# Sequence block with delta-rule mixing, product-key experts and sparse attention

A Trainium2 kernel in Tile, and a series of changes to it. Each change is traced through the code, then its result is given.

Weights stream through `advance`: four `raw` slots are filled on the sync queue, ScalarE takes a sum of squares for a power-of-two scale, and each unit of kind `split` becomes a high and a low F16 part in an `sp` or `usp` tile, which `mm3` multiplies in three matmuls. `select` picks the top product keys; for 384 tokens `gate_chunk` stores gates to `gd` in DRAM, and for the other 128 tokens the indices go to `rowi`. The second stage walks `stage2`: `gelu` tiles are loaded or computed by `expert_down`, `combine` turns a pair into `cexp` tiles, and `expert_up` adds the product to the residual. Meanwhile `tick` paces 256 indirect row fetches through the `ring` slots. Semaphores and slot waits are generated from the accesses of each tile, so order rests mainly on data dependences, slot releases, the order of first writes within a tag and the `issue_after` edges.

## The inputs

The reference program's inputs, by name, type and shape:

~~~text
x: float32 [1, 512, 1024]
mix_norm_w: float32 [1, 1024]
w_in: float32 [1, 1024, 6672]
pool_w: float32 [1, 4, 128, 128]
pool_scale: float32 [1, 512]
conv_w: float32 [1, 4, 3072]
a_log: float32 [1, 8]
dt_bias: float32 [1, 8]
dn_norm_w: float32 [1, 128]
w_pool_up: float32 [1, 512, 1024]
w_dn_up: float32 [1, 1024, 1024]
w_mix_out: float32 [1, 1024, 1024]
ffn_norm_w: float32 [1, 1024]
peer_w_query: float32 [1, 1024, 2048]
peer_keys_1: float32 [1, 8, 128, 128]
peer_keys_2: float32 [1, 8, 128, 128]
peer_down: float32 [1, 16384, 1024]
peer_up: float32 [1, 16384, 1024]
final_norm_w: float32 [1024]
c_2: float32 [1, 1024]
w_ada_2: float32 [1, 1024, 3072]
b_ada_2: float32 [1, 3072]
g_pre_2: float32 [1, 1024]
g_post_2: float32 [1, 1024]
w_in_2: float32 [1, 1024, 5144]
pe_cmp_k_2: float32 [1, 32, 64]
pe_cmp_v_2: float32 [1, 32, 64]
w_cmp_k1_2: float32 [1, 2048, 256]
w_cmp_k2_2: float32 [1, 256, 64]
w_cmp_v1_2: float32 [1, 2048, 256]
w_cmp_v2_2: float32 [1, 256, 64]
w_o_nsa_2: float32 [1, 512, 1024]
w_o_swa_2: float32 [1, 512, 1024]
w_out_2: float32 [1, 1024, 1024]
sinks_2: float32 [1, 8]
~~~

## The kernel

This version passes the check below. Parts that the changes do not touch are left out, as marked.

~~~python
from contextlib import ExitStack
import numpy as np
import concourse.bass as bass
import concourse.tile as tile
from concourse import mybir
from concourse._compat import with_exitstack
F32 = mybir.dt.float32
F16 = mybir.dt.float16
BF16 = mybir.dt.bfloat16
I32 = mybir.dt.int32
U32 = mybir.dt.uint32
AF = mybir.ActivationFunctionType
ALU = mybir.AluOpType
AX = mybir.AxisListType
PSUM = bass.MemoryType.PSUM
DRAM = bass.MemoryType.DRAM
P = 128
S = 512
D = 1024
KD = 8
NH = 8
NCH = 4
EPS = 1e-6
NEG = -1e30
PAIRS = [(a, b) for a in range(16) for b in range(16) if (a + 1) * (b + 1) <= 16]
GSC = 16384.0
NPAIR = len(PAIRS)
FIRST = [16, 24, 29, 33, 36, 38, 40, 42, 43, 44, 45, 46, 47, 48, 49, 1000]
PAIR_ROWS = [(0, 1, 16), (1, 1, 8), (2, 1, 5), (3, 1, 4), (4, 1, 3), (5, 3, 2), (8, 8, 1)]
PC = {}
# ... lines 31 to 36 left out
NPC = _n
# ... lines 38 to 51 left out
def shape_constants():
    p = np.arange(P)
    c1 = np.zeros((P, NC1), np.float32)
    def put(c, t, name, v):
        o, w = t[name]
        v = np.asarray(v, np.float32)
        c[: v.shape[0], o:o + w] = v.reshape(v.shape[0], w)
# ... lines 59 to 86 left out
    put(c2, C2, "qs", 0.125 / slopes[np.arange(4)[None] + 4 * (p[:, None] // 64)])
    step = np.append(np.diff([0] + FIRST)[:15], 0)
    c3 = np.concatenate([np.repeat(v, 8) for v in (np.array(FIRST), step, np.arange(16))] + [np.repeat(np.arange(P), 2)])
    return c1, c2, np.broadcast_to(c3[None], (P, c3.size)).astype(np.float16)
R1 = 20
TD = 384
RING = 4
SPB = 3
GB = 3
PLAN = "D s1 D g0 D g1 D g2 D g3 D s2 D g4 D g5 D g6 D g7 D s3 g8 D g9 g10 D g11"
QD = (0, 1, 1, 1, 1, 1, 1, 1)
SL3 = 40
DEC = 17
GS, GJ, GT = (0,) * 8 + (1, 1, 1, 1), 200, (0, 0)
K0 = 6.0
URGENT = {"d1": (0, 0), "d": (50, 50), "u": (50, 50)}
TK = (1.9, 1.1, 0.9, 0.5, 0.8)
@with_exitstack
def tile_model(ctx: ExitStack, tc: tile.TileContext, A, out, dbg=None, stop=None):
    nc = tc.nc
    dbg = dbg or {}
    def dump(name, ap):
        if name in dbg:
            nc.sync.dma_start(dbg[name], ap)
    V, G, T = nc.vector, nc.gpsimd, nc.tensor
    side = [V]
    act = nc.scalar.activation
    cp = ctx.enter_context(tc.tile_pool(name="consts", bufs=1))
    res = ctx.enter_context(tc.tile_pool(name="resid", bufs=1))
    xp = ctx.enter_context(tc.tile_pool(name="xparts", bufs=1))
    smp = ctx.enter_context(tc.tile_pool(name="small", bufs=2))
    wp = ctx.enter_context(tc.tile_pool(name="wstream", bufs=1))
    banks = {}
    def psum_pools(stack, **sizes):
        banks.clear()
        for name, bufs in sizes.items():
            banks[name] = stack.enter_context(tc.tile_pool(name="ps" + name, bufs=bufs, space=PSUM))
    ps1 = ExitStack()
    psum_pools(ps1, pm=3, pa=4, pt=1)
    drp = ctx.enter_context(tc.tile_pool(name="dram", bufs=1, space=DRAM))
    phase = ExitStack()
    pools = {}
    def slab(name, shape=(P, 512), dt=F32):
        if pools["s"] is None:
            return pools["x"].tile([P, D], F32, tag="ring", name=name, bufs=RING)[:, :512]
        return pools["s"].tile(list(shape), dt, tag="slab", name=name)
    def ptile(name, shape, dt=F32):
        return pools["p"].tile(list(shape), dt, tag="p", name=name)
    def pm(name="pm", shape=(P, 512)):
        return banks["pm"].tile(list(shape), F32, tag="pm", name=name)
    def pa(name="pa", shape=(P, 512)):
        return banks["pa"].tile(list(shape), F32, tag="pa", name=name)
    hT = res.tile([P, KD, S], F32, name="hT")
    for i in range(4):
        nc.sync.dma_start(hT[:, 2 * i:2 * i + 2, :], A["xT"][:, 2 * i:2 * i + 2, :])
    pc = cp.tile([P, NPC], F32, name="pc")
    nc.scalar.dma_start(pc, A["pc"])
    c1 = cp.tile([P, NC1], F32, name="c1")
    nc.sync.dma_start(c1, A["c1"])
    c3 = cp.tile([P, 5 * P], F16, name="c3")
    def k1(name):
        o, w = C1[name]
        return c1[:, o:o + w]
    def pcol(name):
        o, w = PC[name]
        return pc[:, o:o + w]
# ... lines 153 to 156 left out
    epsc = cp.tile([P, 1], F32, name="epsc")
    V.memset(epsc, EPS)
    ones_b = cp.tile([P, P], BF16, name="ones_b")
    V.memset(ones_b, 1.0)
    sel3 = cp.tile([P, 8], BF16, name="sel3")
    V.tensor_copy(sel3, k1("sel3"))
    rows3 = cp.tile([P, S], BF16, name="rows3")
    V.memset(rows3, 0.0)
    rows3g = cp.tile([P, S], BF16, name="rows3g")
    V.memset(rows3g, 0.0)
    def pow2(ss, n, nm):
        sb = ss.bitcast(BF16)
        q = "pt" if "pt" in banks else "pm"
        ps = banks[q].tile([P, 1], F32, tag=q, name="ps_ss")
        for u in range(n):
            T.matmul(ps, ones_b, sb[:, 2 * u + 1:2 * u + 2], start=(u == 0), stop=(u == n - 1))
        mi = smp.tile([P, 1], I32, tag="mi", name="mi", bufs=4)
        V.tensor_scalar(mi, ps.bitcast(I32), 1, 0x7F800000, op0=ALU.logical_shift_right, op1=ALU.bitwise_and)
        sc = smp.tile([P, 2], I32, tag="sc" + nm, name="sc" + nm, bufs=(6 if nm == "w" else 1))
        V.tensor_scalar(sc[:, 0:1], mi, -1.0, float(204 << 23), op0=ALU.mult, op1=ALU.add)
        side[0].tensor_scalar(sc[:, 1:2], mi, 1.0, float(50 << 23), op0=ALU.mult, op1=ALU.add)
        f = sc.bitcast(F32)
        return f[:, 0:1], f[:, 1:2]
    seq, place = [], {}
    def plan(key, src, n, kind, group=None, usplit=False):
        place[key] = len(seq)
        seq.append(dict(key=key, src=src, n=n, kind=kind, group=group or key, usplit=usplit))
    plan("ab", A["w_ab"], 320, "split")
    for u in range(26):
        plan(("in", u), A["w_in"][u], 2048, "split")
        if u >= 14:
            plan(("ada", u - 14), A["w_ada"][u - 14], 2048, "raw")
    for u in range(2):
        plan(("pool_up", u), A["w_pool_up"][u], 2048, "split", group="pool_up")
    for u in range(4):
        plan(("dn_up", u), A["w_dn_up"][u], 2048, "split")
    for u in range(4):
        plan(("mix", u), A["w_mix_out"][u], 2048, "split")
    plan("keys", A["keys"], 2048, "raw")
    order, fresh = [], list(range(R1 // 2, 16))
    for i in range(R1 // 2):
        order.append(i)
        while fresh and len(order) * R1 < (i + 1) * 32:
            order.append(fresh.pop(0))
    early_ = lambda q: 2 * q < R1
    halves_ = lambda q: [("D", g, u) for g in (2 * q, 2 * q + 1) for u in range(2)]
    slots = [[[] for _ in range(4)] for _ in order]
    for i, q in enumerate(order):
        if i > 1 and not early_(q):
            free = [s for w in slots[i - 2:i - 1] for s in w]
            for j, x in enumerate(halves_(q)):
                free[j * len(free) // 4].append(x)
    stage2 = [("L", order[0])] + ([("L", order[1])] if early_(order[1]) else halves_(order[1])) + [("C", order[0])]
    for i, q in enumerate(order):
        if i + 1 < 16:
            stage2.append(("C", order[i + 1]))
        if i + 2 < 16 and early_(order[i + 2]):
            stage2.append(("L", order[i + 2]))
        for u in range(4):
            stage2 += [("U", q, u)] + slots[i][u]
    def plan_down(g, u):
        plan(("d", g, u), A["down"][g * 2 + u], 2048, "split")
    nd = 0
    for u in range(8):
        for g in range(nd, nd + QD[u]):
            plan_down(g, 0)
            plan_down(g, 1)
        nd += QD[u]
        plan(("q", u), A["w_query"][u], 2048, "split")
    for g in range(nd, R1):
        plan_down(g, 0)
        plan_down(g, 1)
    for x in stage2:
        if x[0] == "D":
            plan_down(*x[1:])
        elif x[0] == "U":
            q, u = x[1:]
            plan(("u", q, u), A["up"][q * 4 + u], 2048, "split", usplit=q != order[15] or u < 2)
    for u in range(2):
        plan(("nat", u), A["w_nat"][u], 4 * 408, "split", group="nat")
    for u in range(2):
        plan(("in2", u), A["w_in2"][u], 2048, "split")
    for src in range(2):
        plan(("in2", 2 + src), A["w_in2"][2 + src], 2048, "split")
    for u in range(4, 15):
        plan(("in2", u), A["w_in2"][u], 2048, "split")
    for u in range(2):
        plan(("nsa", u), A["w_o_nsa"][u], 2048, "split")
    for u in range(15, 19):
        plan(("in2", u), A["w_in2"][u], 2048, "split")
    for u in range(2):
        plan(("swa", u), A["w_o_swa"][u], 2048, "split")
    for u in range(4):
        plan(("out", u), A["w_out"][u], 2048, "split")
    members = {}
    for e in seq:
        members.setdefault(e["group"], []).append(e)
    at = {"load": 0, "stat": 0, "split": 0}
    LOAD, STAT, SPLIT = 3, 3, 1
    gstat, hold = {}, [place["nat", 0]]
    rq = {"t": -K0, "in": 0, "out": 0}
    def advance(i, loads=False, split=0):
        while at["load"] <= min(i + LOAD, len(seq) - 1):
            e = seq[at["load"]]
            e["raw"] = wp.tile([P, 2048], F32, tag="raw", name="raw", bufs=4)
            nc.sync.dma_start(e["raw"][:, :e["n"]], e["src"])
            at["load"] += 1
        if loads:
            return
        def stat():
            e = seq[at["stat"]]
            at["stat"] += 1
            if e["kind"] == "raw":
                return
            m = members[e["group"]]
            j = m.index(e)
            if j == 0:
                gstat[e["group"]] = smp.tile([P, 4], F32, tag="ss", name="ss", bufs=4)
            junk = wp.tile([P, 2048], BF16, tag="junk", name="junk", bufs=1)
            ss = gstat[e["group"]]
            act(junk[:, :e["n"]], e["raw"][:, :e["n"]], AF.Square, accum_out=ss[:, j:j + 1])
            if j == len(m) - 1:
                s, inv = pow2(ss, len(m), "w")
                for x in m:
                    x["s"], x["inv"] = s, inv
        def split_unit():
            e = seq[at["split"]]
            if e["kind"] != "raw":
                n = e["n"]
                if e["usplit"]:
                    sp = pools["2"].tile([P, 2, 2048], F16, tag="usp", name="usp", bufs=2)
                else:
                    sp = wp.tile([P, 2, 2048], F16, tag="sp", name="sp", bufs=SPB)
                act(sp[:, 0, :n], e["raw"][:, :n], AF.Copy, scale=e["s"])
                rq["lo"] = V.scalar_tensor_tensor(sp[:, 1, :n], e["raw"][:, :n], e["s"], sp[:, 0, :n],
                                                  op0=ALU.mult, op1=ALU.subtract)
                e["sp"] = sp
            at["split"] += 1
        def ahead(k):
            key = seq[at[k]]["key"]
            name = "d1" if key[0] == "d" and (key[1] < R1 or key[1] // 2 in order[1:2]) else key[0]
            p = URGENT.get(name, (0, 0))[k == "split"]
            return tc.high_priority(p) if p else ExitStack()
        while at["stat"] <= min(i + STAT, len(seq) - 1):
            with ahead("stat"):
                stat()
        while at["split"] <= min(i + (split or SPLIT), len(seq) - 1):
            if seq[at["split"]]["kind"] != "raw" and "s" not in seq[at["split"]] or at["split"] == hold[0]:
                break
            with ahead("split"):
                split_unit()
    def need(key):
        i = place[key]
        advance(i)
        e = seq[i]
        assert e["kind"] == "raw" or "sp" in e, key
        return e
    def raw(key):
        e = need(key)
        return e["raw"][:, :e["n"]]
    def descale(e, isx, k=1.0):
        d = smp.tile([P, 1], F32, tag="dsc", name="dsc", bufs=6)
        side[0].tensor_scalar(d, e["inv"], isx, k, op0=ALU.mult, op1=ALU.mult)
        return d
    def mm3(ps, wh, wl, xh, xl, start, stop):
        T.matmul(ps, wh, xh, start=start, stop=False)
        T.matmul(ps, wh, xl, start=False, stop=False)
        T.matmul(ps, wl, xh, start=False, stop=stop)
    def proj3(ps, e, o, x):
        w = e["sp"].rearrange("p a (c k m) -> p a c k m", c=2, k=KD)
        for k in range(KD):
            mm3(ps, w[:, 0, o, k], w[:, 1, o, k], x[k][0], x[k][1], k == 0, k == KD - 1)
    def norm_add(nm, x, w=None, eng=V):
        n = x.shape[-1]
        sq = slab("sq")[:, :n]
        act(sq, x, AF.Square, scale=1.0 if w is None else w)
        if "acc" in nm:
            eng.tensor_tensor(nm["acc"], nm["acc"], sq, op=ALU.add)
        else:
            nm["acc"] = sq
    def norm_cols(nm):
        nt = nm["acc"].shape[-1] // P
        ps = pa("ps_n", (P, 4))
        for i in range(nt):
            T.matmul(ps[:, i:i + 1], nm["acc"][:, i * P:i * P + P], ones[:, 0:1], start=True, stop=True)
        return ps[:, 0:nt]
    def rstd_cols(v):
        r = smp.tile([P, 4], F32, tag="rstd", name="rstd", bufs=6)[:, 0:v.shape[-1]]
        act(r, v, AF.Sqrt, bias=epsc, scale=1.0 / D)
        V.reciprocal(r, r)
        return r
    def cols_bcast(r):
        nt = r.shape[-1]
        ps = pa("ps_nb")
        for i in range(nt):
            T.matmul(ps[:, i * P:i * P + P], r[:, i:i + 1].to_broadcast([P, P]), ident, start=True, stop=True)
        return ps[:, 0:nt * P]
    def weight_bound(wcol, n, nm):
        jk = smp.tile([P, 16], F32, tag="wbj", name="wbj", bufs=1)
        ss = smp.tile([P, 4], F32, tag="wbs", name="wbs", bufs=1)
        V.scalar_tensor_tensor(jk[:, :n], wcol, 1.0, wcol, op0=ALU.mult, op1=ALU.mult, accum_out=ss[:, 0:1])
        return pow2(ss, 1, nm)
    def norm3_scale(wname, nm):
        w = pcol(wname)
        s, inv = weight_bound(w, 8, nm)
        sx = cp.tile([P, 3], F32, name="sx" + nm)
        V.tensor_scalar(sx[:, 0:1], s, 1.0 / 32.0, None, op0=ALU.mult)
        V.tensor_scalar(sx[:, 1:2], inv, 32.0, None, op0=ALU.mult)
        ws = cp.tile([P, 8], F32, name="ws" + nm)
        V.tensor_scalar(ws, w, sx[:, 0:1], None, op0=ALU.mult)
        return ws, sx[:, 1:2], (s, inv)
    def norm3(nm, sl, ws, each=None, pool=False):
        r = cols_bcast(rstd_cols(norm_cols(nm)))
        for k in range(KD):
            v = slab("nv")[:, :sl.stop - sl.start]
            V.scalar_tensor_tensor(v, xs[k][:, sl], ws[:, k:k + 1], r, op0=ALU.mult, op1=ALU.mult)
            if each is not None:
                each(k, v)
            nc.scalar.copy(xn[k][0][:, sl], v)
            (G if pool and k % 2 else V).tensor_tensor(xn[k][1][:, sl], v, xn[k][0][:, sl], op=ALU.subtract)
    def spread3(rows3, v):
        t = slab("sp_r")
        b = slab("sp_b", dt=BF16)
        V.tensor_copy(rows3[0:8], v)
        V.tensor_tensor(t[0:8], v, rows3[0:8], op=ALU.subtract)
        V.tensor_copy(b[0:8], t[0:8])
        V.tensor_copy(rows3[32:40], b[0:8])
        V.tensor_tensor(rows3[64:72], t[0:8], b[0:8], op=ALU.subtract)
    def row_bcast(ps, j):
        T.matmul(ps, sel3[0:96, j:j + 1].to_broadcast([96, P]), rows3[0:96], start=True, stop=True)
    xs = [hT[:, k, :] for k in range(KD)]
    xnp = [xp.tile([P, 2, S], F16, name=f"xn{k}") for k in range(KD)]
    xn = [(t[:, 0], t[:, 1]) for t in xnp]
    HA, HB = slice(0, 256), slice(256, 512)
    pools["s"] = phase.enter_context(tc.tile_pool(name="slab1", bufs=22))
    pools["q"] = phase.enter_context(tc.tile_pool(name="q8", bufs=6))
    q8 = lambda nm, shape=(P, NCH, 4, P), dt=F32: pools["q"].tile(list(shape), dt, tag="q8", name=nm)
# ... lines 394 to 400 left out
    def in_tile(ct):
        e = need(("in", ct // 2))
        ps = pm("ps_in")
        proj3(ps, e, ct % 2, xn)
        if "dsc" not in e:
            e["dsc"] = descale(e, isx)
        if ct % 2 and ct >= 28:
            modulation(ct // 2 - 14)
        return ps, e["dsc"]
# ... lines 410 to 417 left out
    def conv_silu(ps, dsc, c, o):
        cw = smp.tile([P, 4], F32, tag="cw", name="cw", bufs=4)
        V.tensor_scalar(cw, conv_w[:, c, :], dsc, None, op0=ALU.mult)
        y = slab("cv")
        V.tensor_scalar(y, ps, cw[:, 3:4], None, op0=ALU.mult)
        for s in (1, 2, 3):
            V.scalar_tensor_tensor(y[:, s:], ps[:, :S - s], cw[:, 3 - s:4 - s], y[:, s:],
                                   op0=ALU.mult, op1=ALU.add)
        act(o, y.rearrange("p (n m) -> p n m", n=NCH), AF.Silu)
    def delta_gen(half, q4, k4, v4_):
# ... lines 428 to 430 left out
        for n in range(NCH):
# ... lines 432 to 457 left out
            L = d2
# ... lines 459 to 483 left out
            for l in range(1, 7):
                lm = slab("lm")
                G.tensor_tensor(v4(lm), v4(L), lb(l), op=ALU.mult)
                px = pa("ps_x")
                for r in range(4):
                    T.matmul(px[:, R4(r)], lm[:, R4(r)], Rm[:, R4(r)], start=True, stop=True)
                x = slab("xinv")
                nc.scalar.copy(x, px)
                yield
                pr = pa("ps_r")
# ... lines 494 to 539 left out
    def decay():
# ... lines 541 to 551 left out
        ea = smp.tile([P, 1], F32, name="ea")
# ... lines 553 to 560 left out
        cols = cp.tile([P, NCH, 40], F32, name="cols")
# ... lines 562 to 567 left out
        ecol_g = cp.tile([P, NCH, 8], F32, name="ecol_g")
        act(ecol_g, gcol, AF.Exp)
        becol = cp.tile([P, NCH, 8], F32, name="becol")
        V.tensor_tensor(becol, ecol_g, bcol, op=ALU.mult)
        kdcol = cp.tile([P, NCH, 8], F32, name="kdcol")
# ... lines 573 to 575 left out
    def steps(i, n):
        if i < len(gens):
            for _ in range(n):
                next(gens[i], 0)
# ... lines 580 to 616 left out
    crow = pools["q"].tile([P, D], F32, tag="crow", name="crow", bufs=1)
    nc.scalar.dma_start(crow, bass.AP(tensor=A["c"].tensor, offset=A["c"].offset, ap=[[0, P], [1, D]]))
    mod = cp.tile([P, 24], F32, name="mod")
    def modulation(u):
        w = raw(("ada", u)).rearrange("p (c m) -> p c m", c=2)
        for c in range(2):
            jk = slab("jkm", (P, D), BF16)
            V.scalar_tensor_tensor(jk, w[:, c, :], 1.0, crow, op0=ALU.mult, op1=ALU.mult,
                                   accum_out=mod[:, u * 2 + c:u * 2 + c + 1])
# ... lines 626 to 636 left out
    pm_ss = smp.tile([P, 8], F32, tag="dss", name="pm_ss", bufs=2)
    def pool_sum(g):
# ... lines 639 to 649 left out
        t = smp.tile([P, 16], F32, name="pfix")
# ... lines 651 to 653 left out
    def pool_map(g):
        ps = pa("ps_pool")
        T.matmul(ps, pwt[:, g, :], pds[g], start=True, stop=True)
        o = pds[g]
        act(o, ps, AF.Copy, scale=pcol("pool_scale")[:, g:g + 1])
        jk = slab("jk")
        act(jk, o, AF.Square, accum_out=pm_ss[:, g:g + 1])
        pm_t.append(o)
    def split_data(v, s, hi, lo):
        act(hi, v, AF.Copy, scale=s)
        V.scalar_tensor_tensor(lo, v, s, hi, op0=ALU.mult, op1=ALU.subtract)
# ... lines 665 to 673 left out
    bb_ss = smp.tile([P, 8], F32, tag="dss", name="bb_ss", bufs=2)
# ... lines 675 to 687 left out
    def out_norm(j):
        half, n = okeys[j]
        ps = pa("ps_rb")
        row_bcast(ps, j)
        o, z = flat(o4[half], n), flat(zo[half], n)
        if half == 0 and n == 1:
            dump("o01", o)
        V.scalar_tensor_tensor(o, o, pcol("dn_norm_w"), ps, op0=ALU.mult, op1=ALU.mult)
        G.tensor_tensor(z, z, o, op=ALU.mult)
        jk = slab("jk")
        act(jk, z, AF.Square, accum_out=bb_ss[:, j:j + 1])
# ... lines 699 to 734 left out
    gscale = cp.tile([P, 8], F32, name="gscale")
    V.scalar_tensor_tensor(gscale, mod[:, 8:16], 1.0, pcol("g_pre"), op0=ALU.add, op1=ALU.mult)
    ggate = cp.tile([P, 8], F32, name="ggate")
    V.tensor_tensor(ggate, mod[:, 16:24], pcol("g_post"), op=ALU.mult)
    hb_ = smp.tile([P, 16], F32, tag="hb", name="hb", bufs=1)
# ... lines 740 to 742 left out
    gss = cp.tile([P, 16], F32, name="gss")
    V.scalar_tensor_tensor(gss[:, 0:8], gscale, sh2, pcol("final_norm_w"), op0=ALU.mult, op1=ALU.mult)
    V.tensor_scalar(gss[:, 8:16], mod[:, 0:8], sh2, None, op0=ALU.mult)
    def range_start(nm):
        t = cp.tile([P, 2], F32, name="rg" + nm)
        V.memset(t[:, 0:1], 2.0 ** 60)
        V.memset(t[:, 1:2], 2.0 ** -60)
        return t
    def range_for(t, e, s, inv):
        c = smp.tile([P, 2], F32, tag="rc", name="rc", bufs=2)
        V.tensor_scalar(c[:, 0:1], e["s"], s, 2.0 ** -16, op0=ALU.mult, op1=ALU.mult)
        V.tensor_scalar(c[:, 1:2], e["inv"], inv, 2.0 ** 16, op0=ALU.mult, op1=ALU.mult)
        V.tensor_tensor(t[:, 0:1], t[:, 0:1], c[:, 0:1], op=ALU.min)
        V.tensor_tensor(t[:, 1:2], t[:, 1:2], c[:, 1:2], op=ALU.max)
    rg = range_start("m")
    for u in range(2):
# ... lines 759 to 769 left out
    for u in range(4):
        e = need(("dn_up", u))
        if u == 0:
            for v in range(4):
                range_for(rg, seq[place[("dn_up", v)]], s_bb, inv_bb)
        dsc = descale(e, inv_bb)
        for c in range(2):
# ... lines 777 to 789 left out
    def mix(u, c, sl):
        e = need(("mix", u))
        if u not in dscs:
            dscs[u] = descale(e, rg[:, 1:2])
        o = xs[u * 2 + c][:, sl]
        ps = pm("ps_mo")[:, :sl.stop - sl.start]
        proj3(ps, e, c, [(a[:, sl], b[:, sl]) for a, b in merged])
        V.scalar_tensor_tensor(o, ps, dscs[u], o, op0=ALU.mult, op1=ALU.add)
        for i, h in enumerate((HA, HB)):
            if sl.start <= h.start and h.stop <= sl.stop:
                norm_add(nrm[i], xs[u * 2 + c][:, h])
    xps = [pa("ps_xr"), pa("ps_xr")]
    def to_rows(k, v):
        T.transpose(xps[k // 4][:, k % 4 * P:k % 4 * P + P], v[:, 0:P], ident)
# ... lines 804 to 818 left out
    px = phase.enter_context(tc.tile_pool(name="px", bufs=1))
    pools["x"] = px
    side[0] = G
    stage1 = ExitStack()
    s1 = stage1.enter_context(tc.tile_pool(name="stage1", bufs=1))
    pools["s"] = stage1.enter_context(tc.tile_pool(name="slab2", bufs=14))
    keys = raw("keys").rearrange("p (j m) -> p j m", j=16)
    xrow = px.tile([P, D], F32, tag="row", name="xrow")
    for i in range(2):
        act(xrow[:, i * 512:i * 512 + 512], xps[i], AF.Copy, scale=isx2)
    xnd = [(a[:, P:], b[:, P:]) for a, b in xn]
    vi = s1.tile([P, 2048], F32, name="vi")
    val = vi[:, 0:1024].rearrange("p (t f h k) -> p t f h k", t=4, f=2, h=NH)
    idx = vi.bitcast(U32)[:, 1024:2048].rearrange("p (t f h k) -> p t f h k", t=4, f=2, h=NH)
    def top16(items):
        for v, w, bv, bi in items:
            V.max(bv[:, 0:8], v)
        for v, w, bv, bi in items:
            V.max_index(bi[:, 0:8], bv[:, 0:8], v)
        for v, w, bv, bi in items:
            V.match_replace(w, bv[:, 0:8], v, -3.0e38)
        for v, w, bv, bi in items:
            V.max(bv[:, 8:16], w)
        for v, w, bv, bi in items:
            V.max_index(bi[:, 8:16], bv[:, 8:16], w)
    wk = cp.tile([P, 2], F32, name="wk")
    V.tensor_scalar(wk[:, 0:1], s_w, 2.0 ** -37, None, op0=ALU.mult)
    V.tensor_scalar(wk[:, 1:2], inv_w, 2.0 ** 23, None, op0=ALU.mult)
    first_, step_, iota_ = (c3[:, i * P:(i + 1) * P].rearrange("p (a h) -> p a h", h=NH) for i in range(3))
    ged = drp.tile([R1, P, 4 * TD], F32, name="gedram")
    rowg = px.tile([P, P], F32, name="rowg")
    rowi = [px.tile([P, 64], I32, name=f"rowi{i}") for i in range(2)]
    rowu = px.tile([P, P], F32, name="rowu")
    iota_m = c3[:, 3 * P:].rearrange("p (m e) -> p m e", e=2)
    selT = s1.tile([P, 4, TD], F16, name="selT")
    i1T, i2T, ghT, glT = (selT[:, i] for i in range(4))
    gd = drp.tile([TD // 32, 2, P, 64, 32], F32, name="gdram")
    lim = [0]
    gelu, gts, cexp, csg, yds = {}, {}, {}, {}, {}
    def expert_down(g, u):
        if u == 0:
            pool, n = (s1, 2) if g < R1 else (pools["2"], GB)
            gelu[g] = pool.tile([P, TD // 32, 4, 32], F32, tag="gelu", name="gelu", bufs=n)
        t, e = gelu[g], need(("d", g, u))
        gs = descale(e, isx2)
        if g // 2 not in csg:
            csg[g // 2] = smp.tile([P, 2, 4], F32, tag="cs", name="cs", bufs=R1 // 2 + 3)
        cs, j = csg[g // 2], g % 2 * 2 + u
        G.tensor_scalar(cs[:, 0, j:j + 1], e["s"], wk[:, 0:1], None, op0=ALU.mult)
        G.tensor_scalar(cs[:, 1, j:j + 1], e["inv"], wk[:, 1:2], None, op0=ALU.mult)
        for c in range(2):
            ps = pm("ps_d")
            proj3(ps[:, :TD], e, c, xnd)
            act(t[:, :, 2 * u + c], ps[:, :TD].rearrange("p (c t) -> p c t", t=32), AF.Gelu, scale=gs)
            tick(TK[0] if g >= R1 else TK[3] if g >= nd else TK[4])
        if g < R1 and u:
            nc.scalar.dma_start(ged[g], gelu.pop(g).rearrange("p c i t -> p (c i t)"))
    LAG = RING - 1
    rows_, ysum = {}, []
    def fetch(s):
        r = px.tile([P, D], F32, tag="ring", name="ring", bufs=RING)
        src = A["down_rows"] if s < P else A["up_rows"]
        G.indirect_dma_start(out=r, out_offset=None, in_=src,
                             in_offset=bass.IndirectOffsetOnAxis(ap=rowi[s % P // 64][:, s % 64:s % 64 + 1], axis=0))
        rows_[s] = r
    def row_step(s):
# ... lines 885 to 893 left out
        if not ysum:
            y = pools["2"].tile([P, D], F32, tag="ysum", name="ysum", bufs=1)
            V.tensor_scalar(y, r, g, None, op0=ALU.mult)
            ysum.append(y)
        else:
            V.scalar_tensor_tensor(ysum[0], r, g, ysum[0], op0=ALU.mult, op1=ALU.add)
    def tick(n):
        if not lim[0]:
            return
        rq["t"] = min(rq["t"] + n, lim[0])
        while rq["out"] < int(rq["t"]) or rq["in"] < LAG:
            while rq["in"] <= min(rq["out"] + LAG, lim[0] - 1):
                fetch(rq["in"])
                rq["in"] += 1
            if rq["out"] >= int(rq["t"]):
                break
            with tc.issue_after(rq["ins" if "ins" in rq else "lo"].ins):
                row_step(rq["out"])
            rq["out"] += 1
    def rows_done():
        tick(1000)
        y = ysum[0]
        for i in range(2):
            ps = pa("ps_yt")
            for j in range(4):
                T.transpose(ps[:, j * P:(j + 1) * P], y[:, (i * 4 + j) * P:(i * 4 + j + 1) * P], ident)
            o = hT[:, i * 4:i * 4 + 4, 0:P]
            V.tensor_tensor(o, o, ps.rearrange("p (j m) -> p j m", j=4), op=ALU.add)
    done = [0]
    def early(n=1):
        for _ in range(n):
            expert_down(done[0], 0)
            expert_down(done[0], 1)
            done[0] += 1
    def over_a(o, a, b, op):
        V.tensor_tensor(o, a, b[:, :, None, :].to_broadcast([P, 16, 16, b.shape[-1]]), op=op)
    def sum_a(o, t):
        n = 8
        while n:
            d = t[:, 0:n] if n > 1 else o
            V.tensor_tensor(d if n > 1 else o[:, None], t[:, 0:n], t[:, n:2 * n], op=ALU.add)
            n //= 2
    def select(tt, h0=0, h1=NH):
        nh, hs = h1 - h0, slice(h0, h1)
        nk = nh * 16
        ih = smp.tile([P, 2, 16, nh], F16, tag="ih", name="ih", bufs=1)
        V.tensor_copy(ih, idx[:, tt, :, hs].rearrange("p f h k -> p f k h"))
        di = smp.tile([P, 16, nh], F16, tag="di", name="di", bufs=1)
# ... lines 942 to 958 left out
        p16, st, i1, i2 = (smp.tile([P, 16, nh], F16, tag=t, name=t, bufs=1) for t in ("p16", "st", "i1", "i2"))
        ge, t1, t2 = (s1.tile([P, 64, 32], F32, tag="stg", name="stg", bufs=3).rearrange("p i t -> p (i t)")
# ... lines 961 to 975 left out
        sm = smp.tile([P, nh, 1], F32, tag="sm", name="sm", bufs=1)
# ... lines 977 to 980 left out
        if tt == 0:
            V.tensor_scalar(i1, i1, float(P), None, op0=ALU.mult)
            V.tensor_tensor(rowi[h0 // 4].rearrange("p (h k) -> p k h", h=nh), i1, i2, op=ALU.add)
            return
        sl = slice((tt - 1) * P, tt * P)
# ... lines 986 to 994 left out
    def gate_chunk(ch):
        stg = [s1.tile([P, 64, 32], F32, tag="stg", name="stg", bufs=3) for _ in range(2)]
        for o8 in range(4):
            t0 = ch * 32 + o8 * 8
            B, Ah, Al = (slab(n_, (P, 4, P, 2), F16) for n_ in ("ohB", "ohA", "ohL"))
            im = iota_m[:, None].to_broadcast([P, 4, P, 2])
# ... lines 1001 to 1006 left out
            for q4 in range(2):
# ... lines 1008 to 1010 left out
                    T.matmul(ps[:, r * P:(r + 1) * P], B[:, q, :, e2], A2[:, q, :, e2], start=True, stop=False)
                    T.matmul(ps[:, r * P:(r + 1) * P], B[:, q, :, e2], Al[:, q, :, e2], start=False, stop=True)
                tl_ = o8 * 8 + q4 * 4
                for hf in range(2):
                    nc.scalar.copy(stg[hf][:, :, tl_:tl_ + 4].rearrange("p i t -> p t i"),
                                   ps.rearrange("p (t i) -> p t i", t=4)[:, :, hf * 64:hf * 64 + 64])
        for hf in range(2):
            nc.scalar.dma_start(gd[ch, hf].rearrange("p i t -> p (i t)"), stg[hf].rearrange("p i t -> p (i t)"))
    qps = {}
    for j in range(16):
        if j % 2 == 0:
            early(QD[j // 2])
        h, f = divmod(j, 2)
        e = need(("q", j // 2))
# ... lines 1025 to 1031 left out
        else:
            ps = pm("ps_q")
            proj3(ps, e, j % 2, xn)
        if "dsc" not in e:
            e["dsc"] = descale(e, isx2)
        qT = slab("pq")
# ... lines 1038 to 1048 left out
    def load_gelu(g):
        t = pools["2"].tile([P, TD // 32, 4, 32], F32, tag="gelu", name="gelu", bufs=GB)
        nc.sync.dma_start(t.rearrange("p c i t -> p (c i t)"), ged[g])
        gelu[g] = t
    def load_gates(g, q=nc.sync):
        gt = pools["2"].tile([P, TD // 32, 4, 32], F32, tag="gt", name="gt", bufs=2)
        hf, o = divmod(g * 4, 64)
        q.dma_start(gt.rearrange("p c i t -> p c (i t)"), gd[:, hf, :, o:o + 4, :].rearrange("c p i t -> p c (i t)"))
        gts[g] = gt
    def combine(*gs):
        cs = csg[gs[0] // 2]
        ca = smp.tile([P, 2], F32, tag="ca", name="ca", bufs=3)
        V.tensor_reduce(ca[:, 0:1], cs[:, 0], AX.X, ALU.min)
        V.tensor_reduce(ca[:, 1:2], cs[:, 1], AX.X, ALU.max)
        csg[gs[0] // 2] = ca
        for g in gs:
            t, gt = gelu.pop(g), gts.pop(g)
            ct = pools["2"].tile([P, 2, 4, TD], F16, tag="cexp", name="cexp", bufs=4)
# ... lines 1067 to 1071 left out
    def expert_up(q, u, piece=None, nm=None):
        sl = piece or slice(0, TD)
        n = sl.stop - sl.start
        e = need(("u", q, u))
        if (q, u) not in yds:
            yds[q, u] = smp.tile([P, 1], F32, tag="yd", name="yd", bufs=5)
            G.tensor_tensor(yds[q, u], e["inv"], csg[q][:, 1:2], op=ALU.mult)
        w8 = e["sp"].rearrange("p a (i m) -> p a i m", i=8)
        for dt_ in (2 * u, 2 * u + 1):
            ps = pm("ps_u") if piece and dt_ % 2 else pa("ps_u")
            for i in range(8):
                ct = cexp[2 * q + i // 4]
                w = w8[:, :, i, dt_ % 2 * P:(dt_ % 2 + 1) * P]
                ch, cl = ct[:, 0, i % 4, sl], ct[:, 1, i % 4, sl].bitcast(BF16)
                mm3(ps[:, :n], w[:, 0], w[:, 1], ch, cl, i == 0, i == 7)
            o = xs[dt_][:, P + sl.start:P + sl.stop]
            rq["ins"] = V.scalar_tensor_tensor(o, ps[:, :n], yds[q, u], o, op0=ALU.mult, op1=ALU.add)
            if nm is not None:
                x = xs[dt_][:, nm[0]]
                norm_add(nm[1], x)
                norm_add(nm[2], x, pcol("final_norm_w")[:, dt_:dt_ + 1], eng=G)
            elif piece is None:
                tick(TK[1] if any(slots[order.index(q)]) else TK[2])
    for op in PLAN.split():
        if op == "D":
            early()
        elif op[0] == "s":
            select(int(op[1:]))
        else:
            gate_chunk(int(op[1:]))
    early(R1 - done[0])
    stage1.close()
    pools["2"] = phase.enter_context(tc.tile_pool(name="stage2", bufs=1))
    pools["s"] = None
    nU, lg = 0, [g for q in order for g in (2 * q, 2 * q + 1)]
    for g in lg[:2]:
        load_gates(g, nc.scalar)
    lim[0] = 2 * P
    for x in stage2:
# ... lines 1111 to 1115 left out
        elif x[0] == "C":
            combine(2 * x[1], 2 * x[1] + 1)
            nU += 2
            for g in lg[nU:nU + 2]:
                load_gates(g)
        elif x[1] != order[15]:
            expert_up(*x[1:])
    rows_done()
    x2s = []
    for sl, pc_ in ((slice(0, 384), slice(0, 256)), (slice(384, 512), slice(256, 384))):
        nm = (sl, {}, {})
        for u in range(4):
            expert_up(order[15], u, pc_, nm)
        n = sl.stop - sl.start
        pA, pB = norm_cols(nm[1]), norm_cols(nm[2])
        r1 = rstd_cols(pA)
        t = smp.tile([P, 4], F32, tag="r1b", name="r1b", bufs=2)[:, :n // P]
# ... lines 1133 to 1139 left out
            V.scalar_tensor_tensor(v, xs[k][:, sl], gss[:, k:k + 1], t, op0=ALU.mult, op1=ALU.mult)
            act(xn[k][0][:, sl], v, AF.Identity, bias=gss[:, 8 + k:9 + k])
            V.scalar_tensor_tensor(xn[k][1][:, sl], v, gss[:, 8 + k:9 + k], xn[k][0][:, sl],
                                   op0=ALU.add, op1=ALU.subtract)
        x2s.append((sl, r1))
    phase.close()
    side[0], hold[0] = V, None
    if stop == "peer":
        return
    pools["s"] = phase.enter_context(tc.tile_pool(name="slab3", bufs=SL3))
    lp = phase.enter_context(tc.tile_pool(name="late", bufs=1))
    c2 = lp.tile([P, NC2], F32, name="c2")
    nc.scalar.dma_start(c2, A["c2"])
    def k2(name):
        o, w = C2[name]
        return c2[:, o:o + w]
    def p2(ct):
        e = need(("in2", ct // 2))
        if ct < 2:
            ps = p01[ct]
        else:
            ps = pm("ps_in2")
            proj3(ps, e, ct % 2, xn)
        if "dsc" not in e:
            e["dsc"] = descale(e, ish2)
        return ps, e["dsc"]
    def tproj(ct, nm, f=AF.Copy, k=None):
        ps, dsc = p2(ct)
        if k is not None:
            d = smp.tile([P, 1], F32, tag="dq", name="dq", bufs=2)
            V.tensor_tensor(d, dsc, k2("qs")[:, k:k + 1], op=ALU.mult)
            dsc = d
        t = slab(nm)
        act(t, ps, f, scale=dsc)
        return t
    wn = [need(("nat", u)) for u in range(2)]
    ndsc = descale(wn[0], ish2)
    vnat, gnsa = [], []
    def first(sl):
        e = need(("in2", 0))
        for c in range(2):
            proj3(p01[c][:, sl], e, c, [(a[:, sl], b[:, sl]) for a, b in xn])
# ... lines 1182 to 1206 left out
    wc2 = lp.tile([P, 2, 192], F32, name="wc2")
# ... lines 1208 to 1211 left out
    for src in range(2):
        ps, dsc = p2(src)
        pk = lp.tile([P, 2, S], F32, tag="pack", name="pack", bufs=2)
# ... lines 1215 to 1228 left out
    for src in range(2):
        pk = pks[src]
        hid = smp.tile([P, 2, 64], F32, tag="hid", name="hid", bufs=1)
# ... lines 1232 to 1239 left out
        if src == 0:
# ... lines 1241 to 1243 left out
            kcc = lp.tile([P, 62], F32, name="kcc")
            V.tensor_copy(kcc, ph[:, 0:62])
            dump("kcc", kcc)
        else:
            for g in range(2):
# ... lines 1249 to 1252 left out
                t = lp.tile([P, 64], F32, name=f"vcc{g}")
                V.tensor_copy(t[0:31], ph[0:31, 0:64])
                vcc.append(t)
    sinks = lp.tile([P, NH], F32, name="sinks")
# ... lines 1257 to 1259 left out
    def cmp_probs(qt):
# ... lines 1261 to 1274 left out
        mx = smp.tile([P, NH], F32, tag="cmx", name="cmx", bufs=2)
        V.tensor_reduce(mx, s3, AX.X, ALU.max)
        V.tensor_tensor(s3, s3, bc(mx), op=ALU.subtract)
        V.tensor_tensor(s3, s3, bc(k2("slope")), op=ALU.mult)
        act(s_[:, 0:248], s_[:, 0:248], AF.Exp)
        l_ = smp.tile([P, NH], F32, tag="cl", name="cl", bufs=2)
# ... lines 1281 to 1297 left out
    HP = lambda j: slice(j, j + 5, 4)
    nsl = k2("nslope")
    def halves(e):
        return slice(e * 64, e * 64 + 64)
    def scores_a(j, qt):
        nk = (qt + 1) * P
        mx = smp.tile([P, 2, 2], F32, tag="mxa", name="mxa", bufs=3)
        ss = {}
        for br, kT_ in enumerate((ksT, kwT)):
# ... lines 1307 to 1310 left out
            for e in range(2):
                s_ = slab("s")
                V.tensor_tensor_reduce(out=s_[:, :nk], in0=pss[e][:, :nk], in1=k2("dist")[:, -nk:], scale=1.0,
                                       scalar=-3.0e38, op0=ALU.add, op1=ALU.max, accum_out=mx[:, br, e:e + 1])
                ss[br, e] = s_
        state[j, qt] = (mx, ss)
    def ptrans(s_, blocks, on_act):
        pt = banks["pp"].tile([P, 512], F32, tag="pp", name="ps_pt")
        for i, sl in enumerate(blocks):
            T.transpose(pt[:, i * P:i * P + P], s_[:, sl], ident)
        t = slab("ptT")
        n = len(blocks) * P
        if on_act:
            nc.scalar.copy(t[:, :n], pt[:, :n])
        else:
            V.tensor_copy(t[:, :n], pt[:, :n])
        return t
    def values_a(j, qt, po):
        nk = (qt + 1) * P
        mx, ss = state.pop((j, qt))
        nm = smp.tile([P, 2, 2], F32, tag="nma", name="nma", bufs=2)
        l_ = smp.tile([P, 2, 2], F32, tag="la", name="la", bufs=2)
# ... lines 1333 to 1343 left out
        for br in range(2):
# ... lines 1345 to 1349 left out
            for b in range(qt + 1):
                for e in range(2):
                    T.matmul(po[halves(e), qsl], vnat[b][:, br * 128 + e * 64:br * 128 + e * 64 + 64],
                             pts[e][:, b * P:b * P + P], start=False, stop=(br == 1 and b == qt))
    def cmp_trans(j):
        for e in range(2):
            pt = banks["pp"].tile([P, 512], F32, tag="pp", name="ps_pt")
            for qt in range(4):
                c = (j + 4 * e) * 31
                T.transpose(pt[0:31, qt * P:qt * P + P], pcmp[qt // 2][:, qt % 2, c:c + 31], ident)
            t = slab("ptC")
            V.tensor_copy(t[0:31], pt[0:31])
            oT["c", e] = t
    def scores_b(j):
        mx = smp.tile([P, 4, 2], F32, tag="mxb", name="mxb", bufs=2)
        ss = {}
        for q2 in range(2):
            pss = [pa("ps_s"), pa("ps_s")]
            for qt in (q2 * 2, q2 * 2 + 1):
                kt0 = max(qt - 1, 0)
                nk = (qt + 1 - kt0) * P
                c = qt % 2 * 256
# ... lines 1372 to 1374 left out
            for e in range(2):
                ss[q2, e] = s_ = slab("s")
                for qt in (q2 * 2, q2 * 2 + 1):
                    nk = P if qt == 0 else 256
                    c = qt % 2 * 256
                    V.tensor_tensor_reduce(out=s_[:, c:c + nk], in0=pss[e][:, c:c + nk], in1=k2("dist_swa")[:, -nk:],
                                           scale=1.0, scalar=-3.0e38, op0=ALU.add, op1=ALU.max,
                                           accum_out=mx[:, qt, e:e + 1])
        state[j, "b"] = (mx, ss)
    def values_b(j, po):
        mx, ss = state.pop((j, "b"))
        b4 = lambda t: t[:, None, HP(j)].to_broadcast([P, 4, 2])
        nm = smp.tile([P, 4, 2], F32, tag="nmb", name="nmb", bufs=2)
        l_ = smp.tile([P, 4, 2], F32, tag="lb", name="lb", bufs=2)
        es = smp.tile([P, 4, 2], F32, tag="esb", name="esb", bufs=2)
# ... lines 1390 to 1419 left out
    def half(dsc):
        d = smp.tile([P, 1], F32, tag="dh", name="dh", bufs=6)
        V.tensor_scalar(d, dsc, 0.5, None, op0=ALU.mult)
        return d
    zt, zc = {}, 13
    def zproj(ab, j):
        ps, dsc = p2(zc + 2 * j + ab)
        d = half(dsc)
        t = slab("zt")
        act(t, ps, AF.Tanh, scale=d)
        V.scalar_tensor_tensor(t, t, 1.0, ps, op0=ALU.add, op1=ALU.mult)
        zt[ab, j] = (t, d)
    o_ss = [smp.tile([P, 4], F32, tag=f"oss{i}", name="o_ss", bufs=1) for i in range(2)]
    def finish(ab, j, po):
        t, d = zt[ab, j]
        V.scalar_tensor_tensor(t, t, d, po, op0=ALU.mult, op1=ALU.mult)
        jk = slab("jk")
        act(jk, t, AF.Square, accum_out=o_ss[ab][:, j:j + 1])
        oT[ab, j] = t
    def mproj(i):
        ps, dsc = p2(21 + i)
        t = slab("mgate")
        act(t, ps, AF.Tanh, scale=half(dsc))
        return t
    mg = []
    units = [(j, x) for j in range(4) for x in (0, 1, 2, 3, "b")]
    def scores(u):
        scores_b(u[0]) if u[1] == "b" else scores_a(*u)
# ... lines 1448 to 1450 left out
    for i, (j, x) in enumerate(units):
        if i + 1 < len(units):
            scores(units[i + 1])
        if x in (0, "b"):
            pos[j] = po = banks["po"].tile([P, 512], F32, tag="po", name="ps_o")
# ... lines 1456 to 1517 left out
    def out_proj(u, c, sl):
        e = need(("out", u))
        if u not in dscs:
            dscs[u] = descale(e, rg[:, 1:2])
        t = ys[u * 2 + c]
        ps = pm("ps_out")[:, :sl.stop - sl.start]
        proj3(ps, e, c, [(a[:, sl], b[:, sl]) for a, b in merx])
        act(t[:, sl], ps, AF.Copy, scale=dscs[u])
        for i, h in enumerate((HA, HB)):
            if sl.start <= h.start and h.stop <= sl.stop:
                norm_add(nrm[i], t[:, h])
    def finish_out(i, sl):
        r = cols_bcast(rstd_cols(norm_cols(nrm[i])))
        for k in range(KD):
            y = ys[k][:, sl]
            V.scalar_tensor_tensor(y, y, ggate[:, k:k + 1], r, op0=ALU.mult, op1=ALU.mult)
            (G if k % 3 == 1 else V).tensor_tensor(y, y, xs[k][:, sl], op=ALU.add)
            nc.sync.dma_start(out[k * P:(k + 1) * P, sl], y)
# ... lines 1536 to 1544 left out
def _tiles(w):
    k, n = w.shape[0] // P, w.shape[1] // P
    return w.reshape(k, P, n, P).transpose(2, 1, 0, 3)
def _units(t, n):
    m = t.shape[0] // n
    return np.ascontiguousarray(t.reshape(m, n, P, -1).transpose(0, 2, 1, 3)).reshape(m, P, -1)
def layout(i):
    f = lambda a: np.asarray(a)
    L = {}
# ... lines 1554 to 1556 left out
    def put(name, v):
        o, w = PC[name]
        pc[: v.shape[0], o:o + w] = v.reshape(v.shape[0], w)
# ... lines 1560 to 1620 left out
def kernel(**inputs):
# ... lines 1622 to 1625 left out
    for name, a in layout(inputs).items():
        arrays[f"in_{name}_dram"] = a
        aps[name] = nc.dram_tensor(f"in_{name}_dram", a.shape, mybir.dt.from_np(a.dtype), kind="ExternalInput").ap()
    out = nc.dram_tensor("out_0_dram", (D, S), F32, kind="ExternalOutput").ap()
# ... lines 1630 to 1634 left out
~~~

## The check

Each version is built for the chip and then run in the instruction-level simulator with its race detector on. The run must end, and the outputs must be finite and agree with the reference within bounds. A version can fail by a data race (a PSUM bank conflict among them), a semaphore race, a deadlock, NaN or inf, wrong values, a read of memory that it has not written, or a refusal by the build. The simulator fills memory that was never written with NaN and refuses most reads of bytes that still belong to an earlier tile. Tile gives a tile its slot at its first write; tiles of one tag take their slots in the order in which the code first writes them, while other ready work may be reordered; a deadlock over slots is found when the kernel is built.

## Change 1, to the kernel above

~~~diff
--- before.py
+++ after.py
@@ -100,7 +100,7 @@
 GS, GJ, GT = (0,) * 8 + (1, 1, 1, 1), 200, (0, 0)
 K0 = 6.0
 URGENT = {"d1": (0, 0), "d": (50, 50), "u": (50, 50)}
-TK = (1.9, 1.1, 0.9, 0.5, 0.8)
+TK = (1.5, 1.1, 1.0, 0.8)
 @with_exitstack
 def tile_model(ctx: ExitStack, tc: tile.TileContext, A, out, dbg=None, stop=None):
     nc = tc.nc
@@ -201,11 +201,13 @@
     early_ = lambda q: 2 * q < R1
     halves_ = lambda q: [("D", g, u) for g in (2 * q, 2 * q + 1) for u in range(2)]
     slots = [[[] for _ in range(4)] for _ in order]
+    last_ = 1
     for i, q in enumerate(order):
         if i > 1 and not early_(q):
-            free = [s for w in slots[i - 2:i - 1] for s in w]
+            free = [s for w in slots[max(last_ - 1, 0):i - 1] for s in w]
             for j, x in enumerate(halves_(q)):
                 free[j * len(free) // 4].append(x)
+            last_ = i
     stage2 = [("L", order[0])] + ([("L", order[1])] if early_(order[1]) else halves_(order[1])) + [("C", order[0])]
     for i, q in enumerate(order):
         if i + 1 < 16:
@@ -847,7 +849,7 @@
     first_, step_, iota_ = (c3[:, i * P:(i + 1) * P].rearrange("p (a h) -> p a h", h=NH) for i in range(3))
     ged = drp.tile([R1, P, 4 * TD], F32, name="gedram")
     rowg = px.tile([P, P], F32, name="rowg")
-    rowi = [px.tile([P, 64], I32, name=f"rowi{i}") for i in range(2)]
+    rowi = [px.tile([P, 64], I32, name="rowi") for _ in range(2)]
     rowu = px.tile([P, P], F32, name="rowu")
     iota_m = c3[:, 3 * P:].rearrange("p (m e) -> p m e", e=2)
     selT = s1.tile([P, 4, TD], F16, name="selT")
@@ -870,7 +872,7 @@
             ps = pm("ps_d")
             proj3(ps[:, :TD], e, c, xnd)
             act(t[:, :, 2 * u + c], ps[:, :TD].rearrange("p (c t) -> p c t", t=32), AF.Gelu, scale=gs)
-            tick(TK[0] if g >= R1 else TK[3] if g >= nd else TK[4])
+            tick(TK[0] if g >= R1 else TK[3])
         if g < R1 and u:
             nc.scalar.dma_start(ged[g], gelu.pop(g).rearrange("p c i t -> p (c i t)"))
     LAG = RING - 1
~~~

The change retunes `TK` to four pacing values, widens the window of `slots` over which later `expert_down` halves are spread, and gives both `rowi` tiles the same name. Two things are to be checked: whether the three `gelu` slots are released in time for every tile written in the new `stage2` order, and whether both `rowi` tiles keep their own storage until the last `fetch` reads them.

With `R1 = 20`, `order` begins 0, 10, 1, 11, 2, 3, 12. In the iteration of pair 11, tiles 24, 6 and 7 hold the three `gelu` slots when `("D", 25, 0)` comes. Next stand `("U", 11, 3)`, which uses `usp` and `pa`, and `("C", 3)`, which pops 6 and 7. Neither needs tile 25, so that wait ends and the first place holds.

`px.tile([P, 64], I32, name="rowi")` has no `tag=`, so its name is its tag, and `px` is opened with `bufs=1`: one slot for two tiles. Heads come in ascending order (`h, f = divmod(j, 2)`), so `rowi[0]` is written first and takes the slot. `fetch` reads `rowi[s % P // 64]`: `rowi[0]` for s = 0–63 and again for 128–191, `rowi[1]` from s = 64.

The write of `rowi[1]` waits for the slot. The slot waits for `fetch(191)`. The `ring` tile of `fetch(191)` is first written after that of `fetch(64)`. `fetch(64)` reads `rowi[1]`, which is still unwritten. The circle is closed, and the build finds a deadlock.

Verdict: it deadlocks.

Result: the version deadlocked.

~~~text
DeadlockException: Deadlock detected!
Tile rowi_5483 (needed by I-7744, InstTensorTensor from kernel.py::985) is waiting for a slot of tag 'rowi' (without tag= or offset=, a tile's tag is its name) of pool 'px' (bufs=1); all of that tag's slots are held by rowi_5482.
Tile i1_7966 (needed by I-7982, InstTensorTensor from kernel.py::936) is waiting for a slot of tag 'i1' (without tag= or offset=, a tile's tag is its name) of pool 'small' (bufs=1); all of that tag's slots are held by i1_7712.
Tile i2_7967 (needed by I-7990, InstTensorTensor from kernel.py::936) is waiting for a slot of tag 'i2' (without tag= or offset=, a tile's tag is its name) of pool 'small' (bufs=1); all of that tag's slots are held by i2_7713.
[cut]
~~~

## Change 2, to the kernel above

~~~diff
--- before.py
+++ after.py
@@ -100,7 +100,7 @@
 GS, GJ, GT = (0,) * 8 + (1, 1, 1, 1), 200, (0, 0)
 K0 = 6.0
 URGENT = {"d1": (0, 0), "d": (50, 50), "u": (50, 50)}
-TK = (1.9, 1.1, 0.9, 0.5, 0.8)
+TK = (1.5, 1.1, 1.0, 0.8)
 @with_exitstack
 def tile_model(ctx: ExitStack, tc: tile.TileContext, A, out, dbg=None, stop=None):
     nc = tc.nc
@@ -870,7 +870,7 @@
             ps = pm("ps_d")
             proj3(ps[:, :TD], e, c, xnd)
             act(t[:, :, 2 * u + c], ps[:, :TD].rearrange("p (c t) -> p c t", t=32), AF.Gelu, scale=gs)
-            tick(TK[0] if g >= R1 else TK[3] if g >= nd else TK[4])
+            tick(TK[0] if g >= R1 else TK[3])
         if g < R1 and u:
             nc.scalar.dma_start(ged[g], gelu.pop(g).rearrange("p c i t -> p (c i t)"))
     LAG = RING - 1
@@ -1091,7 +1091,7 @@
                 norm_add(nm[1], x)
                 norm_add(nm[2], x, pcol("final_norm_w")[:, dt_:dt_ + 1], eng=G)
             elif piece is None:
-                tick(TK[1] if any(slots[order.index(q)]) else TK[2])
+                tick(TK[1] if 2 * q >= R1 else TK[2])
     for op in PLAN.split():
         if op == "D":
             early()
~~~

The change replaces the five `TK` pacing values with four, drops the `nd` distinction in `expert_down`, and selects the `expert_up` pace by `2 * q >= R1`. Two things are to be checked: whether the edges that `issue_after` adds in `tick` form no cycle with waits for `ring` slots, and whether all 256 rows are taken exactly once before `rows_done` transposes `ysum`.

`LAG = RING - 1` is 3, and `tick` fetches only while `rq["in"] <= min(rq["out"] + LAG, lim[0] - 1)`. When `fetch(s)` is written, `row_step(0)` to `row_step(s - 4)` already stand before it, so four `ring` slots cover rows s-3 to s. `fetch` lies outside the `issue_after` block. The edge ties `row_step` to `rq["ins"]` or `rq["lo"]`, an instruction recorded before that tick: the add in `expert_up` or the low part in `split_unit`. Neither reads a `ring` tile. The `ring` slot waits and these edges all point to earlier code, so no cycle forms at any pace.

The indices used, `TK[0]` to `TK[3]`, exist in the new tuple, and a pace only moves `rq["t"]`. `rq["out"]` rises by one per `row_step`, after the inner loop has fetched that row. `lim[0]` is `2 * P`, so `tick(1000)` in `rows_done` sets `rq["t"]` to 256, and the loop ends only when `rq["out"]` is 256. The transposes of `y = ysum[0]` come afterwards and read the tile that these steps write. Each row is taken exactly once.

Verdict: it passes the check.

Result: the version passed the check.

## Change 3, to the kernel above

~~~diff
--- before.py
+++ after.py
@@ -301,7 +301,7 @@
             with ahead("stat"):
                 stat()
         while at["split"] <= min(i + (split or SPLIT), len(seq) - 1):
-            if seq[at["split"]]["kind"] != "raw" and "s" not in seq[at["split"]] or at["split"] == hold[0]:
+            if seq[at["split"]]["kind"] != "raw" and "s" not in seq[at["split"]]:
                 break
             with ahead("split"):
                 split_unit()
~~~

The change removes the `hold` test from `advance`, so the split of `("nat", 0)` may be issued while the last `expert_up` units are being processed. Two things are to be checked: whether the `sp` tag has a slot for that split while both pieces still read the units of `order[15]`, and whether the `scw` scale of group `nat` stays valid until its last reader.

`order[15]` is 9, and `usplit=q != order[15] or u < 2` sends units (9, 2) and (9, 3) to `sp`, while (9, 0) and (9, 1) take `usp`. At `("u", 9, 3)` `advance` splits one unit further, so `("nat", 0)` is split there. The second piece calls `need` with the same or smaller indices and adds no split. `SPB` is 3: two slots hold (9, 2) and (9, 3), and the third last served `("d", 31, 1)` or an earlier unit, whose matmuls stand in the iteration of pair 7 or before it. The split waits for nothing later in the code.

`STAT` is 3, so by that call `stat` has run for both `nat` units, and `"s"` is set. The tag `scw` has six slots. From (9, 0) on, its tiles are four for pair 9, one for `nat` and one for `("in2", 0)`: six. The seventh, for `("in2", 1)`, is written at `need(("nat", 0))`, after `yds` has read all four `inv` columns of pair 9. A slot is released only when every accessor is done, `ndsc = descale(wn[0], ish2)` included, so the scale stays valid.

Verdict: it passes the check.

Result: the version passed the check.

## Change 4, to the kernel above

~~~diff
--- before.py
+++ after.py
@@ -201,11 +201,13 @@
     early_ = lambda q: 2 * q < R1
     halves_ = lambda q: [("D", g, u) for g in (2 * q, 2 * q + 1) for u in range(2)]
     slots = [[[] for _ in range(4)] for _ in order]
+    last_ = 1
     for i, q in enumerate(order):
         if i > 1 and not early_(q):
-            free = [s for w in slots[i - 2:i - 1] for s in w]
+            free = [s for w in slots[max(last_ - 1, 0):i - 1] for s in w]
             for j, x in enumerate(halves_(q)):
                 free[j * len(free) // 4].append(x)
+            last_ = i
     stage2 = [("L", order[0])] + ([("L", order[1])] if early_(order[1]) else halves_(order[1])) + [("C", order[0])]
     for i, q in enumerate(order):
         if i + 1 < 16:
~~~

The change spreads the `expert_down` halves of each later pair over all `slots` since the previous such pair instead of over one pair's. Two things are to be checked: whether every `("D", g, u)` entry precedes the `("C", q)` entry that consumes it in `stage2`, and whether three `gelu` slots can serve the loaded and computed tiles in their new first-write order.

`order` is 0, 10, 1, 11, 2, 3, 12, 4, 5, 13, 6, 14, 7, 8, 15, 9. The later pairs after the first sit at i = 3, 6, 9, 11 and 14, and their windows are `slots` 0–1, 2–4, 5–7, 8–9 and 10–12. Each ends at i-2, while `("C", order[i])` opens iteration i-1. Every half precedes its combine.

With three `gelu` slots, iteration 3 holds tiles 24, 6 and 7 when `("D", 25, 0)` arrives. Only `("U", 11, 3)` lies between it and `("C", 3)`. The stalled half keeps two of three `pm` banks; the U unit uses `usp` and `pa`, so it runs. Its matmuls are the last readers of pair 11's two `cexp` tiles, which gives pair 3 its slots. `combine` then pops 6, and tile 25 is written.

Tiles 27 and 31 meet the same arrangement: `("U", 12, 3)` and `("C", 5)` free 10 and 11; `("U", 14, 3)` and `("C", 8)` free 16 and 17. Tile 21 at the start waits for `("C", 0)`, which needs neither 20 nor 21. At all other points at most three tiles are live, so no wait is circular.

Verdict: it passes the check.

Result: the version passed the check.

## Change 5, on top of change 2

~~~diff
--- before.py
+++ after.py
@@ -90,9 +90,9 @@
     return c1, c2, np.broadcast_to(c3[None], (P, c3.size)).astype(np.float16)
 R1 = 20
 TD = 384
-RING = 4
-SPB = 3
-GB = 3
+RING = 5
+SPB = 2
+GB = 4
 PLAN = "D s1 D g0 D g1 D g2 D g3 D s2 D g4 D g5 D g6 D g7 D s3 g8 D g9 g10 D g11"
 QD = (0, 1, 1, 1, 1, 1, 1, 1)
 SL3 = 40
@@ -253,7 +253,7 @@
         members.setdefault(e["group"], []).append(e)
     at = {"load": 0, "stat": 0, "split": 0}
     LOAD, STAT, SPLIT = 3, 3, 1
-    gstat, hold = {}, [place["nat", 0]]
+    gstat = {}
     rq = {"t": -K0, "in": 0, "out": 0}
     def advance(i, loads=False, split=0):
         while at["load"] <= min(i + LOAD, len(seq) - 1):
@@ -301,7 +301,7 @@
             with ahead("stat"):
                 stat()
         while at["split"] <= min(i + (split or SPLIT), len(seq) - 1):
-            if seq[at["split"]]["kind"] != "raw" and "s" not in seq[at["split"]] or at["split"] == hold[0]:
+            if seq[at["split"]]["kind"] != "raw" and "s" not in seq[at["split"]]:
                 break
             with ahead("split"):
                 split_unit()
@@ -847,7 +847,7 @@
     first_, step_, iota_ = (c3[:, i * P:(i + 1) * P].rearrange("p (a h) -> p a h", h=NH) for i in range(3))
     ged = drp.tile([R1, P, 4 * TD], F32, name="gedram")
     rowg = px.tile([P, P], F32, name="rowg")
-    rowi = [px.tile([P, 64], I32, name=f"rowi{i}") for i in range(2)]
+    rowi = [px.tile([P, 64], I32, name="rowi") for _ in range(2)]
     rowu = px.tile([P, P], F32, name="rowu")
     iota_m = c3[:, 3 * P:].rearrange("p (m e) -> p m e", e=2)
     selT = s1.tile([P, 4, TD], F16, name="selT")
@@ -1143,7 +1143,7 @@
                                    op0=ALU.add, op1=ALU.subtract)
         x2s.append((sl, r1))
     phase.close()
-    side[0], hold[0] = V, None
+    side[0] = V
     if stop == "peer":
         return
     pools["s"] = phase.enter_context(tc.tile_pool(name="slab3", bufs=SL3))
~~~

The change sets `RING` to 5, `SPB` to 2 and `GB` to 4, removes the `hold` test, and gives the two `rowi` tiles one name. Two things are to be checked: whether both halves that `select` writes into `rowi` can be live together until `fetch` has read them, and whether two `sp` slots suffice where `("nat", 0)` is split beside the units of `order[15]`.

The list `px.tile([P, 64], I32, name="rowi") for _ in range(2)` gives both tiles one name and no `tag=`, so they share one tag, and `px` has `bufs=1`. The loop over j takes heads in ascending order, so `rowi[h0 // 4]` with `h0` 0 is written first and owns the slot. `fetch` indexes `rowi[s % P // 64]`: the up rows 128–191 read `rowi[0]` again, after rows 64–127 have read `rowi[1]`.

`rowi[1]` cannot be written until `rowi[0]` is released. That release needs `fetch(191)`. `ring` tiles are first written in code order, so `fetch(191)` stands behind `fetch(64)`, also with five slots. `fetch(64)` needs `rowi[1]` written. One slot is asked to hold two live tiles, and the circle is closed.

At the second place, (9, 2) and (9, 3) fill both `sp` slots, and the split of `("nat", 0)` waits for the second piece's matmuls on them. Those read `cexp` and the units, nothing of `nat`, so that wait would end. The build stops on `rowi` with a deadlock.

Verdict: it deadlocks.

Result: the version deadlocked.

~~~text
DeadlockException: Deadlock detected!
Tile rowi_5483 (needed by I-7748, InstTensorTensor from kernel.py::983) is waiting for a slot of tag 'rowi' (without tag= or offset=, a tile's tag is its name) of pool 'px' (bufs=1); all of that tag's slots are held by rowi_5482.
Tile i1_7970 (needed by I-7986, InstTensorTensor from kernel.py::934) is waiting for a slot of tag 'i1' (without tag= or offset=, a tile's tag is its name) of pool 'small' (bufs=1); all of that tag's slots are held by i1_7716.
Tile i2_7971 (needed by I-7994, InstTensorTensor from kernel.py::934) is waiting for a slot of tag 'i2' (without tag= or offset=, a tile's tag is its name) of pool 'small' (bufs=1); all of that tag's slots are held by i2_7717.
[cut]
~~~

## Change 6, on top of change 2

~~~diff
--- before.py
+++ after.py
@@ -90,9 +90,9 @@
     return c1, c2, np.broadcast_to(c3[None], (P, c3.size)).astype(np.float16)
 R1 = 20
 TD = 384
-RING = 4
-SPB = 3
-GB = 3
+RING = 5
+SPB = 2
+GB = 4
 PLAN = "D s1 D g0 D g1 D g2 D g3 D s2 D g4 D g5 D g6 D g7 D s3 g8 D g9 g10 D g11"
 QD = (0, 1, 1, 1, 1, 1, 1, 1)
 SL3 = 40
@@ -201,11 +201,13 @@
     early_ = lambda q: 2 * q < R1
     halves_ = lambda q: [("D", g, u) for g in (2 * q, 2 * q + 1) for u in range(2)]
     slots = [[[] for _ in range(4)] for _ in order]
+    last_ = 1
     for i, q in enumerate(order):
         if i > 1 and not early_(q):
-            free = [s for w in slots[i - 2:i - 1] for s in w]
+            free = [s for w in slots[max(last_ - 1, 0):i - 1] for s in w]
             for j, x in enumerate(halves_(q)):
                 free[j * len(free) // 4].append(x)
+            last_ = i
     stage2 = [("L", order[0])] + ([("L", order[1])] if early_(order[1]) else halves_(order[1])) + [("C", order[0])]
     for i, q in enumerate(order):
         if i + 1 < 16:
@@ -253,7 +255,7 @@
         members.setdefault(e["group"], []).append(e)
     at = {"load": 0, "stat": 0, "split": 0}
     LOAD, STAT, SPLIT = 3, 3, 1
-    gstat, hold = {}, [place["nat", 0]]
+    gstat = {}
     rq = {"t": -K0, "in": 0, "out": 0}
     def advance(i, loads=False, split=0):
         while at["load"] <= min(i + LOAD, len(seq) - 1):
@@ -301,7 +303,7 @@
             with ahead("stat"):
                 stat()
         while at["split"] <= min(i + (split or SPLIT), len(seq) - 1):
-            if seq[at["split"]]["kind"] != "raw" and "s" not in seq[at["split"]] or at["split"] == hold[0]:
+            if seq[at["split"]]["kind"] != "raw" and "s" not in seq[at["split"]]:
                 break
             with ahead("split"):
                 split_unit()
@@ -847,7 +849,7 @@
     first_, step_, iota_ = (c3[:, i * P:(i + 1) * P].rearrange("p (a h) -> p a h", h=NH) for i in range(3))
     ged = drp.tile([R1, P, 4 * TD], F32, name="gedram")
     rowg = px.tile([P, P], F32, name="rowg")
-    rowi = [px.tile([P, 64], I32, name=f"rowi{i}") for i in range(2)]
+    rowi = [px.tile([P, 64], I32, name="rowi") for _ in range(2)]
     rowu = px.tile([P, P], F32, name="rowu")
     iota_m = c3[:, 3 * P:].rearrange("p (m e) -> p m e", e=2)
     selT = s1.tile([P, 4, TD], F16, name="selT")
@@ -1143,7 +1145,7 @@
                                    op0=ALU.add, op1=ALU.subtract)
         x2s.append((sl, r1))
     phase.close()
-    side[0], hold[0] = V, None
+    side[0] = V
     if stop == "peer":
         return
     pools["s"] = phase.enter_context(tc.tile_pool(name="slab3", bufs=SL3))
~~~

The change resizes `RING`, `SPB` and `GB`, spreads `expert_down` halves over a wider window of `slots`, removes `hold`, and gives both `rowi` tiles one name. Two things are to be checked: whether four `gelu` slots can serve the new `stage2` order without a circular wait, and whether each `rowi` tile can be written and held until its last `fetch`.

The new windows put at most four `gelu` tiles in flight. At the start 0, 1, 20 and 21 are live before `("C", 0)`. In the iteration of pair 11 they are 24, 6, 7 and 25, until `("C", 3)` pops 6 and 7; pairs 12 and 14 give four in the same way. `GB = 4` supplies a slot for each, so no first write waits for a later combine, and this place holds.

Both index tiles now come from `px.tile([P, 64], I32, name="rowi")`. Without `tag=` the name is the tag, and `px` was opened with `bufs=1`, so a single slot exists. `select` for the lower heads writes `rowi[0]` first and takes it. Through `rowi[s % P // 64]`, `fetch` uses `rowi[0]` for rows 0–63 and 128–191, and `rowi[1]` for 64–127 and 192–255.

The add into `rowi[1]` waits for the release of `rowi[0]`, whose last reader is `fetch(191)`. That fetch writes its `ring` tile only after `fetch(64)` has written its own, and `fetch(64)` waits for the add into `rowi[1]`. Nothing in this circle can move, so the build ends in a deadlock.

Verdict: it deadlocks.

Result: the version deadlocked.

~~~text
DeadlockException: Deadlock detected!
Tile rowi_5483 (needed by I-7748, InstTensorTensor from kernel.py::985) is waiting for a slot of tag 'rowi' (without tag= or offset=, a tile's tag is its name) of pool 'px' (bufs=1); all of that tag's slots are held by rowi_5482.
Tile i1_7970 (needed by I-7986, InstTensorTensor from kernel.py::936) is waiting for a slot of tag 'i1' (without tag= or offset=, a tile's tag is its name) of pool 'small' (bufs=1); all of that tag's slots are held by i1_7716.
Tile i2_7971 (needed by I-7994, InstTensorTensor from kernel.py::936) is waiting for a slot of tag 'i2' (without tag= or offset=, a tile's tag is its name) of pool 'small' (bufs=1); all of that tag's slots are held by i2_7717.
[cut]
~~~
